# A change to a kernel

A Trainium2 kernel in Tile for eight cores. Each change is traced through the code before it is run; then its result is given, and at the end why.

## The inputs

From the reference program:

~~~python
D_MODEL = 1024
BATCH = 1
SEQ = 512
DEPTH = 2
CTX_LEN = 256
GRID_W = 64
HEAD_DIM = 64
FOURIER_W = 256
FOURIER_GROUPS = 4
ATTN_HEADS = 6
ATTN_KV_HEADS = 2
ATTN_GROUP = ATTN_HEADS // ATTN_KV_HEADS
ATTN_W = ATTN_HEADS * HEAD_DIM
KV_W = ATTN_KV_HEADS * HEAD_DIM
RWKV_HEADS = 6
RWKV_W = RWKV_HEADS * HEAD_DIM
MIX_W = FOURIER_W + ATTN_W + RWKV_W
WINDOW = 128
BLOCK = 128
ROPE_BASE = 10000.0
DECAY_LORA = 64
ICLR_LORA = 64
GATE_LORA = 128
CONV_W = 3
FFN_DIM = 2752
N_MOD = 9
NORM_EPS = 1e-6
GN_EPS = 64e-5
IN_WIDTHS = (FOURIER_W, ATTN_W, KV_W, KV_W, RWKV_W, RWKV_W, RWKV_W, DECAY_LORA, DECAY_LORA, ICLR_LORA, ICLR_LORA, GATE_LORA)
IN_W = FOURIER_W + ATTN_W + 2 * KV_W + 3 * RWKV_W + 2 * DECAY_LORA + 2 * ICLR_LORA + GATE_LORA
kernel_name = 'hybrid_fourier_swa_rwkv7_prefix_dit'
_drawn_inputs = setup_float32
def setup_float32(seed: int = 0) -> dict:
    key = jax.random.key(0)
    ks = jax.random.split(key, 32)
    L, D, F = DEPTH, D_MODEL, FFN_DIM
    f32 = jnp.float32
    def nrm(i, shape, scale):
        return jax.random.normal(ks[i], shape, f32) * scale
    return {
        'x': nrm(0, (BATCH, SEQ, D), 1.0),
        'c': nrm(1, (BATCH, D), 1.0),
        'ctx': nrm(2, (BATCH, CTX_LEN, D), 1.0),
        'c_ctx': nrm(3, (D,), 1.0),
        'mod_w': nrm(4, (L, D, N_MOD * D), 0.5 * D ** -0.5),
        'mod_b': nrm(5, (L, N_MOD * D), 0.02),
        'norm_g': 1.0 + nrm(6, (L, 6, D), 0.05),
        'ffn1_wi': nrm(7, (L, D, 2 * F), D ** -0.5),
        'ffn1_wo': nrm(8, (L, F, D), F ** -0.5),
        'mix_w_in': nrm(9, (L, D, IN_W), D ** -0.5),
        'mix_w_out': nrm(10, (L, MIX_W, D), MIX_W ** -0.5),
        'attn_sink': nrm(11, (L, ATTN_HEADS), 0.5),
        'rwkv_conv': nrm(12, (L, CONV_W, 3 * RWKV_W), 0.2).at[:, CONV_W // 2].add(1.0),
        'rwkv_w0': jax.random.uniform(ks[13], (L, 2, RWKV_W), f32, -6.0, 1.0),
        'rwkv_w2': nrm(14, (L, 2, DECAY_LORA, RWKV_W), 0.1),
        'rwkv_a0': nrm(15, (L, 2, RWKV_W), 0.5),
        'rwkv_a2': nrm(16, (L, 2, ICLR_LORA, RWKV_W), 0.5 * ICLR_LORA ** -0.5),
        'rwkv_g2': nrm(17, (L, GATE_LORA, RWKV_W), GATE_LORA ** -0.5),
        'rwkv_k_k': 0.85 + nrm(18, (L, RWKV_W), 0.05),
        'rwkv_k_a': 1.0 + nrm(19, (L, RWKV_W), 0.05),
        'rwkv_r_k': nrm(20, (L, RWKV_HEADS, HEAD_DIM), 0.1),
        'rwkv_ln_g': 1.0 + nrm(21, (L, RWKV_W), 0.05),
        'rwkv_ln_b': nrm(22, (L, RWKV_W), 0.02),
        'ffn2_wi': nrm(23, (L, D, 2 * F), D ** -0.5),
        'ffn2_wo': nrm(24, (L, F, D), F ** -0.5),
    }
def setup_float32(seed=0):
    import zlib
    import numpy as np
    out = dict(_drawn_inputs(seed))
    spreads = {}
    factors = {'attn_sink': 64.0,
     'rwkv_w2': 4.426,
     'rwkv_k_k': 15.117,
     'rwkv_k_a': 3.852,
     'rwkv_ln_g': 13.609,
     'rwkv_ln_b': 33.991}
    for name, (base, spread) in spreads.items():
        noise = np.random.default_rng([zlib.crc32(name.encode()), seed]).standard_normal(out[name].shape)
        drawn = base * np.exp(spread * noise) if base else spread * noise
        out[name] = jnp.asarray(drawn.astype(out[name].dtype))
    for name, factor in factors.items():
        out[name] = (out[name] * factor).astype(out[name].dtype)
    return out
def setup_inputs():
    return {k: jnp.asarray(v).astype(jnp.bfloat16) for k, v in setup_float32(0).items()}
~~~

## The kernel

This version passes the check below. Parts that the changes do not touch are left out, as marked.

~~~python
import numpy as np
import ml_dtypes
import concourse.bass as bass
from concourse import mybir
from concourse.kernels.custom_comms import mesh
F32 = mybir.dt.float32
BF = mybir.dt.bfloat16
ALU = mybir.AluOpType
ACT = mybir.ActivationFunctionType
AX = mybir.AxisListType
G8 = [list(range(8))]
AXES = ("core_a", "core_b", "hbm")
# ... lines 13 to 31 left out
def _consts():
# ... lines 33 to 39 left out
    st = [same & lt, same & lt.T]
# ... lines 41 to 62 left out
    pm = np.zeros((128, 128), np.float32)
# ... lines 64 to 66 left out
    rope = np.zeros((8, 128, 2, 2, 96), np.float32)
    for r in range(8):
        ang = np.zeros((128, 96))
        for dd in range(128):
            f = dd % 32
            if f < 16:
                ang[dd, :64] = r * inv[f]
            else:
                ang[dd, :64] = np.arange(64) * inv[f - 16]
        sg = np.where(d % 64 < 32, -1.0, 1.0)[:, None]
        co, si = np.cos(ang), np.sin(ang) * sg
# ... lines 78 to 90 stand in the diff
        ql = np.arange(64) + 64 * r
        qc = np.arange(32) + 32 * r
        for R in range(8):
            kl = np.arange(64) + 64 * R
            kc = np.arange(32) + 32 * R
            th = 2 * np.pi * ((kl[:, None] * ql[None]) % 512) / 512
            df[r, :64, R, 0:64] = np.cos(th) / np.sqrt(512)
            df[r, :64, R, 96:160] = np.sin(th) / np.sqrt(512)
            th = 2 * np.pi * ((kc[:, None] * qc[None]) % 256) / 256
            df[r, 64:, R, 64:96] = np.cos(th) / np.sqrt(256)
            df[r, 64:, R, 160:192] = np.sin(th) / np.sqrt(256)
    c["dft"] = _bf(df.astype(np.float32))
    f = np.arange(64)
    th = 2 * np.pi * ((f[:, None] * f[None]) % 64) / 64
    cd = np.zeros((128, 2, 128))
# ... lines 106 to 108 left out
    c["cd"] = _bf(cd.astype(np.float32))
# ... lines 110 to 122 left out
class _Kern:
    def __init__(self, tc, ins, outs):
        self.tc, self.nc, self.ins, self.outs = tc, tc.nc, ins, outs
        self.flip = 0
    def ps(self, shape, dt=F32, tag="ps"):
        return self.psum.tile(shape, dt, name=tag, tag=tag, bufs={"ps": 5, "at": 2, "atp": 1}[tag])
    def after(self, dma, inst):
        if inst is not None:
            self.tc.add_manual_dep(dma.ins, inst.ins.name, mybir.DependencyInfo(mybir.DependencyClass.Sync, mybir.DependencyReason.DATA), reason="pace")
        return dma
    def load(self, out, in_):
        d = self.nc.sync.dma_start(out=out, in_=in_)
        self.after(d, self.gate)
        return d
    def feed(self, inst, n=1):
        self.gate = inst
# ... lines 139 to 145 left out
    def copy(self, out, in_):
        self.flip ^= 1
        if self.flip:
            self.nc.scalar.copy(out, in_)
        else:
            self.nc.vector.tensor_copy(out, in_)
    def acopy(self, out, in_):
        self.nc.scalar.copy(out, in_)
    def vcopy(self, out, in_):
        self.nc.vector.tensor_copy(out, in_)
    def tt(self, out, a, b, op, eng=None):
        (eng or self.nc.vector).tensor_tensor(out=out, in0=a, in1=b, op=op)
    def stt(self, out, a, s, b, op0, op1):
        self.nc.vector.scalar_tensor_tensor(out=out, in0=a, scalar=s, in1=b, op0=op0, op1=op1)
    def mm(self, out, lhsT, rhs, start=True, stop=True):
        return self.nc.tensor.matmul(out, lhsT, rhs, start=start, stop=stop)
# ... lines 162 to 164 left out
        nc.scalar.activation(tmp, x, ACT.Exp, scale=-1.0)
        nc.scalar.activation(tmp, tmp, ACT.Ln, bias=self.b_one[0:n])
        nc.scalar.activation(out, tmp, ACT.Exp, scale=-1.0)
    def run(self):
        tc, nc, ins = self.tc, self.nc, self.ins
        self.gate = None
# ... lines 171 to 173 left out
        with tc.sbuf_pool(name="cst", bufs=1) as cst, tc.sbuf_pool(name="wts", bufs=2) as wts, \
# ... lines 175 to 178 left out
            with tc.sbuf_pool(name="ffnA", bufs=1, reuse_waits="tile") as p:
                self.rounds([self.ffn_in(0, 0, c, p) for c in range(3)])
                rest = self.ffn(0, 0, p, [], lambda c: self.chain(self.ffn_post(0, 0, c), self.mix_in(0, c)))
                self.drain(rest)
            self.mixer(0)
            with tc.sbuf_pool(name="ffnB", bufs=1, reuse_waits="tile") as p:
# ... lines 185 to 187 left out
                self.drain(rest)
            self.mixer(1)
            with tc.sbuf_pool(name="ffnC", bufs=1, reuse_waits="tile") as p:
                self.rounds([self.chain(self.mix_post(1, c), self.ffn_in(1, 1, c, p)) for c in range(2)])
                rest = self.ffn(1, 1, p, [], lambda c: self.chain(self.ffn_post(1, 1, c), self.final(c, p)))
                self.drain(rest)
# ... lines 194 to 198 left out
    def step(g):
        if g is not None:
            next(g, None)
    @staticmethod
    def drain(gens):
        for g in gens:
            for _ in g:
                pass
# ... lines 207 to 218 left out
    def setup(self):
        tc, nc, ins, cst = self.tc, self.nc, self.ins, self.cst
# ... lines 221 to 224 left out
        C = {}
        mpc = tc.sbuf_pool(name="modp", bufs=1)
        mp = mpc.__enter__()
# ... lines 228 to 249 left out
        self.C = C
        ld("ident")
        self.ident = C["ident"]
# ... lines 253 to 258 left out
        self.b_eps, self.b_gn, self.b_one = bia[:, 0:1], bia[:, 1:2], bia[:, 2:3]
# ... lines 260 to 266 left out
        self.RhT = cst.tile([128, 12, 96], BF, name="RhT")
        nc.gpsimd.memset(self.RhT[:], 0.0)
        self.xs = [cst.tile([128, 8, 32], F32, name="x%d" % c) for c in range(3)]
        pt = self.ps([128, 8, 96], BF)
        for k in range(8):
            nc.tensor.transpose(pt[:, k, :], xt[:, k * 128:(k + 1) * 128], self.ident[0:96, 0:96])
        for c in range(3):
            self.copy(self.xs[c][:], pt[:, :, 32 * c:32 * c + 32])
        pr = self.ps([128, 2, 128], BF)
        for i in range(2):
            nc.tensor.transpose(pr[:, i, :], rows[:, i, :], self.ident[:])
        rT = cst.tile([128, 2, 128], F32, name="rT")
        nc.vector.tensor_copy(rT[:], pr[:])
        self.gT = rT[:, 0, 0:96].rearrange("p (l g k) -> p l g k", l=2, g=6)
        self.mbT = rT[:, 1, 16:34].rearrange("p (l t) -> p l t", l=2)
        self.convT = rT[:, 1, 34:88].rearrange("p (l m) -> p l m", l=2)
        cT = rT[:, 1, 0:16]
        th = cst.tile([128, 16], F32, name="cth")
        self.sigmoid(th[:], cT, th[:])
        scT = self.scT = cst.tile([128, 8, 2], BF, name="scT")
        self.tt(scT[:].rearrange("p k c -> p c k"), th[:].rearrange("p (c k) -> p c k", c=2), cT.rearrange("p (c k) -> p c k", c=2), ALU.mult)
        self.modA = cst.tile([128, L, 3, 8, 2], F32, name="modA")
        self.modB = cst.tile([128, L, 3, 8, 2], F32, name="modB")
# ... lines 290 to 297 stand in the diff
        nc.gpsimd.memset(self.lw2[:], 0.0)
        self.la2 = cst.tile([128, 2, 384], BF, name="la2")
        nc.gpsimd.memset(self.la2[:], 0.0)
# ... lines 301 to 307 stand in the diff
        mpc.__exit__(None, None, None)
        self.ld, self.arrs = ld, arrs
    def mods(self, l, mw, stream):
# ... lines 311 to 318 stand in the diff
        self.msend = nc.vector.tensor_tensor(out=msend[:].rearrange("p (t c) -> p t c", c=2), in0=pm[:],
                                             in1=self.mbT[:, l, :].unsqueeze(2).to_broadcast([128, 9, 2]), op=ALU.add)
        mall = mp.tile([128, 8, 18], F32, name="mall")
        self.gather(mall[:], msend[:], stream)
        mv = mall[:].rearrange("p r f -> p (r f)").rearrange("p (i k c) -> p i k c", i=9, k=8)
        for j in range(3):
            gp = self.gT[:, l, 2 * j, :].unsqueeze(2).to_broadcast([128, 8, 2])
            gq = self.gT[:, l, 2 * j + 1, :].unsqueeze(2).to_broadcast([128, 8, 2])
            self.stt(self.modA[:, l, j], mv[:, 3 * j + 1], 1.0, gp, ALU.add, ALU.mult)
            nc.vector.tensor_copy(self.modB[:, l, j], mv[:, 3 * j])
            self.stt(self.modC[:, l, j], mv[:, 3 * j + 2], 0.5 if j != 1 else 1.0, gq, ALU.mult, ALU.mult)
    def rstd_of(self, c, pieces):
        nc, pool = self.nc, self.nrm
        sq = pool.tile([128, 8, 32], BF, name="nsq%d" % c, tag="nsq%d" % c)
        for k0, h in pieces:
            nc.scalar.activation(sq[:, k0:k0 + h.shape[1], :], h, ACT.Square)
        yield
# ... lines 336 to 352 left out
    def postnorm(self, l, j, c, pieces):
        x = self.xs[c]
        oc = self.nrm.tile([128, 8, 32], F32, name="noc%d" % c, tag="nxa%d" % c)
# ... lines 356 to 367 left out
    def load_ffn(self, l, which):
        nc, ins, pid = self.nc, self.ins, self.pid
        nm = "ffn1" if which == 0 else "ffn2"
# ... lines 371 to 389 left out
    def ffn(self, l, which, p, pend, make_tail):
        tc, nc, ins = self.tc, self.nc, self.ins
# ... lines 392 to 411 left out
        def W(c, d2s):
            for d2 in d2s:
                if d2 == 0:
                    send[c] = p.tile([128, 8, 8, 32], BF, name="send%d" % c)
                po = self.ps([128, 2, 8, 32], tag="at")
# ... lines 417 to 426 left out
        st = self.step
# ... lines 428 to 435 left out
        with tc.manual_schedule(engines={mybir.EngineType.PE}):
            if pend:
# ... lines 438 to 440 left out
                self.drain(pend)
# ... lines 442 to 445 left out
            if n == 3:
# ... lines 447 to 450 left out
                self.drain(t[0:1])
            else:
                st(t[0]); W(1, (0, 1)); st(t[0]); W(1, (2, 3)); st(t[0])
                self.drain(t[0:1])
        return t[1:]
    def ffn_post(self, l, which, c):
        po = self.ps([128, 8, 32])
# ... lines 458 to 461 left out
    def load_mix(self, l):
        src = self.ins["mix_w_in"][l].rearrange("(k p) f -> p k f", p=128)
        def w(k):
            if k == 0:
                self.w_in = self.wmix.tile([128, 8, IN_W], BF, name="w_in", offset=0)
            self.load(self.w_in[:, k], src[:, k])
        return [lambda k=k: w(k) for k in range(8)] + [lambda: self.load_mix_small(l)]
    def load_mix_small(self, l):
        nc, ins = self.nc, self.ins
        for z in range(2):
            self.load(self.lw2[64 * z:64 * z + 64, z, :], ins["rwkv_w2"][l, z])
            self.load(self.la2[64 * z:64 * z + 64, z, :], ins["rwkv_a2"][l, z])
        self.load(self.lb[0:1, 0, :], ins["rwkv_w0"][l:l + 1].rearrange("o z c -> o (z c)"))
        self.load(self.lb[0:1, 1, :], ins["rwkv_a0"][l:l + 1].rearrange("o z c -> o (z c)"))
        g2 = self.wmix.tile([128, 384], BF, name="g2", offset=55296)
        self.load(g2[:], ins["rwkv_g2"][l])
        pr = self.wmix.tile([96, 5, 384], BF, name="prow", offset=56064)
        for i, k in enumerate(("rwkv_k_k", "rwkv_k_a", "rwkv_r_k", "rwkv_ln_g", "rwkv_ln_b")):
            a = ins[k][l:l + 1]
# ... lines 481 to 490 stand in the diff
                                           in1=self.convT[:, l, :].unsqueeze(2).to_broadcast([128, 27, 128]), op=ALU.mult), self.gate)
        self.diag = diag
    def load_wout(self, l):
        wo = self.wmix.tile([128, 8, D], BF, name="w_out", offset=38912)
        src = self.ins["mix_w_out"][l].rearrange("(k p) f -> p k f", p=128)
        for kk in range(2):
            self.load(wo[:, 4 * kk:4 * kk + 4], src[:, 4 * kk:4 * kk + 4])
        self.w_out = wo
    def mixer(self, l):
        tc, nc, C = self.tc, self.nc, self.C
        ident = self.ident
        w = self.w_in
        with tc.sbuf_pool(name="mix%d" % l, bufs=1) as p:
            h = self.hm
            def proj(ps_ap, cols):
                for k in range(8):
                    self.mm(ps_ap, cols(k), h[:, k, 0:96], k == 0, k == 7)
# ... lines 508 to 510 left out
            ball = p.tile([128, 8, 32], BF, name="ball")
# ... lines 512 to 548 left out
            self.mm(pp[:].rearrange("p t q -> p (t q)"), C["perm"][:], qs[:].rearrange("p t q -> p (t q)"))
            qr = p.tile([128, 4, 96], F32, name="qr")
            t2 = p.tile([128, 4, 96], F32, name="qr2")
            rope = C["rope"]
            nc.gpsimd.tensor_tensor(out=qr[:, 0:3], in0=qs[:, 0:3], in1=rope[:, 0, 0:1, :].to_broadcast([128, 3, 96]), op=ALU.mult)
            nc.gpsimd.tensor_tensor(out=qr[:, 3:4], in0=qs[:, 3:4], in1=rope[:, 0, 1:2, :], op=ALU.mult)
            self.tt(t2[:, 0:3], pp[:, 0:3], rope[:, 1, 0:1, :].to_broadcast([128, 3, 96]), ALU.mult)
            self.tt(t2[:, 3:4], pp[:, 3:4], rope[:, 1, 1:2, :], ALU.mult)
            kT = p.tile([128, 96], BF, name="kTs")
            self.tt(kT[:], qr[:, 3], t2[:, 3], ALU.add)
            kall = p.tile([128, 8, 96], BF, name="kall")
            fvall = p.tile([96, 8, 384], BF, name="fvall")
            with tc.collective(replica_groups=G8, shared_outs=[kall[:], fvall[:]], sems=2, stream="kv") as cc:
                s2, s3 = cc.sems
                i2 = cc.remote_dma_broadcast_einops(kall[:], kT[:], remote_sem=s2, repeat="R p f -> S p R f")
                i3 = cc.remote_dma_broadcast_einops(fvall[:], fvs[:], remote_sem=s3, repeat="R p f -> S p R f")
# ... lines 565 to 592 stand in the diff
        pz = self.ps([128, 2, 192], tag="at")
        for ft in range(2):
            for R in range(8):
                self.mm(pz[:, ft, :], fvall[:, R, ft * 128:(ft + 1) * 128], C["dft"][:, R, :], R == 0, R == 7)
        cz = p.tile([128, 2, 192], BF, name="cz")
        nc.scalar.copy(cz[:], pz[:])
        py = self.ps([128, 2, 96], tag="at")
        for ft in range(2):
# ... lines 601 to 660 stand in the diff
        pl = self.ps([128, 3, 96])
        for i, o in enumerate((O_LW, O_LA, O_G)):
            proj(pl[:, i, :], lambda k, o=o: w[:, k, o:o + 128])
        lw_in = p.tile([128, 96], BF, name="lw_in")
        nc.scalar.activation(lw_in[:], pl[:, 0, :], ACT.Tanh)
        la_in = p.tile([128, 96], BF, name="la_in")
        nc.scalar.copy(la_in[:], pl[:, 1, :])
        tg = p.tile([128, 96], F32, name="lg_t")
        nc.scalar.activation(tg[:], pl[:, 2, :], ACT.Tanh, scale=0.5)
        lg_in = p.tile([128, 96], BF, name="lg_in")
        nc.vector.tensor_scalar(out=lg_in[:], in0=tg[:], scalar1=0.5, scalar2=0.5, op0=ALU.mult, op1=ALU.add)
        self.lo = (lw_in, la_in, lg_in)
    def lora_mid(self, p):
        nc = self.nc
        lw_in, la_in, lg_in = self.lo
# ... lines 676 to 688 left out
        cst = -0.5 * float(np.exp(-0.5))
# ... lines 690 to 692 left out
        gate = p.tile([96, 384], BF, name="gate")
        nc.scalar.copy(gate[:], pg[:])
        self.lo = (lw, at_, gate)
    def rwkv_decay(self, p, l):
        nc, C = self.nc, self.C
        pr = self.prow
        lw, at_, gate = self.lo
# ... lines 700 to 723 left out
        Dg = p.tile([128, 12, 64], F32, name="Dg")
# ... lines 725 to 742 left out
        self.dec = (Pin, Pex, naP, Pinv, naE, Pend, gate, Dg)
    def rwkv_conv(self, p, zp):
        tc, nc, C = self.tc, self.nc, self.C
        ident = self.ident
        id96 = ident[0:96, 0:96]
        pr = self.prow
        Pin, Pex, naP, mP, naE, mE, gate, Dg = self.dec
        diag = self.diag
        rkv = p.tile([96, 3, 384], BF, name="rkv")
        for q in (1, 0, 2):
            pc = self.ps([96, 384])
            for t3 in range(3):
                t = q * 3 + t3
                for j in range(3):
                    self.gate = self.mm(pc[0:64, t3 * 128:(t3 + 1) * 128], zp[:, t, j:j + 64], diag[:, j * 9 + t, :], j == 0, j == 2)
                for j in range(3):
# ... lines 759 to 764 stand in the diff
        id96 = ident[0:96, 0:96]
# ... lines 766 to 772 stand in the diff
        nc.scalar.activation(sq[:], kkr[:], ACT.Square)
        ss = p.tile([96, 6], F32, name="kkss")
        nc.vector.tensor_reduce(out=ss[:], in_=sq[:].rearrange("p (h d) -> p h d", h=6), axis=AX.X, op=ALU.add)
        nc.vector.tensor_scalar(out=ss[:], in0=ss[:], scalar1=1e-24, scalar2=None, op0=ALU.max)
        rn = p.tile([96, 6], F32, name="kkrn")
        nc.gpsimd.tensor_tensor(out=rn[:], in0=ss[:], in1=self.nhalf[0:96, 0:1].to_broadcast([96, 6]), op=ALU.pow)
        def v2(t):
            return t.rearrange("p (z c) -> p z c", z=2)
        def bz(t):
            return t.unsqueeze(1).to_broadcast([96, 2, 384])
        at = p.tile([96, 768], BF, name="at")
        rt = p.tile([96, 768], BF, name="rt")
        bt = p.tile([96, 768], BF, name="bt")
        kt = p.tile([96, 768], BF, name="kt")
        self.tt(v2(kt[:]), bz(k), v2(mP[:]), ALU.mult)
        self.tt(v2(rt[:]), bz(r), v2(Pin[:]), ALU.mult)
        kkn = p.tile([96, 384], BF, name="kkn")
        self.stt(kkn[:].rearrange("p (h d) -> p h d", h=6), kkr[:].rearrange("p (h d) -> p h d", h=6), -1.0,
                 rn[:].unsqueeze(2).to_broadcast([96, 6, 64]), ALU.mult, ALU.mult)
# ... lines 792 to 796 left out
        for src, dst in ((kt, kTt), (rt, 1), (at, 0), (bt, bT)):
            pt = self.ps([128, 6, 96], BF)
# ... lines 799 to 808 left out
        bend = p.tile([96, 768], BF, name="bend", tag="b")
        kend = p.tile([96, 768], BF, name="kend", tag="kd")
        self.tt(v2(bend[:]), bz(kkn[:]), v2(naE[:]), ALU.mult)
        self.tt(v2(kend[:]), bz(k), v2(mE[:]), ALU.mult)
        S = self.wmix.tile([96, 12, 4, 96], BF, name="S", offset=0)
        mk = C["mask"]
        for qi, lt in ((0, bT), (1, kTt)):
            for j in range(6):
                z = j // 3
                pc = self.ps([96, 2, 2, 96])
                self.mm(pc[:].rearrange("p e q t -> p e (q t)"), lt[:, j, :], arT[:, :, j, :])
                self.tt(S[:, 2 * j:2 * j + 2, 2 * qi, :], pc[:, :, 0, :], mk[:, z:z + 1, 0:96].to_broadcast([96, 2, 96]), ALU.mult)
                nc.scalar.copy(S[:, 2 * j:2 * j + 2, 2 * qi + 1, :], pc[:, :, 1, :])
        lev = C["lev"]
        def xt(nm, o):
            return self.wmix.tile([96, 12, 96], BF, name=nm, tag=nm, offset=o, bufs=2)
        def levmul(out, i, eng):
            for z in range(2):
                us = slice(6 * z, 6 * z + 6)
                r = eng.tensor_tensor(out=out[:, us, :], in0=S[:, us, 0, :], in1=lev[:, i, z:z + 1, :].to_broadcast([96, 6, 96]), op=ALU.mult)
            return r
        XT = xt("XT", 18432)
        levmul(XT, 0, nc.vector)
        self.tt(XT[:], XT[:], id96.unsqueeze(1).to_broadcast([96, 12, 96]), ALU.add)
        LTs = []
        for i in range(1, 6):
# ... lines 835 to 840 stand in the diff
            for u in range(6):
                nc.tensor.transpose(pt[:, u, :], XT[:, 6 * g + u, :], id96)
            self.copy(X[:, 6 * g:6 * g + 6, :], pt[:])
        LV = p.tile([96, 12, 64], BF, name="LV", tag="Pin")
        for i in range(1, 6):
            last = i == 5
            Gp = xt("Gp", 13824)
            XTn = xt("XT", 18432)
            Xn = None if last else xt("X", 23040)
            for g in range(3):
                us = slice(4 * g, 4 * g + 4)
                pc = self.ps([96, 4, 96])
                for u in range(4):
                    self.mm(pc[:, u, :], LTs[i - 1][:, 4 * g + u, :], X[:, 4 * g + u, :])
                self.tt(Gp[:, us, :], pc[:], id96.unsqueeze(1).to_broadcast([96, 4, 96]), ALU.add)
            for g in range(3):
                us = slice(4 * g, 4 * g + 4)
                if not last:
                    pa = self.ps([96, 4, 96])
                    for u in range(4):
                        self.mm(pa[:, u, :], XT[:, 4 * g + u, :], Gp[:, 4 * g + u, :])
                    self.acopy(Xn[:, us, :], pa[:])
                pb = self.ps([96, 4, 96])
                for u in range(4):
                    self.mm(pb[:, u, :], Gp[:, 4 * g + u, :], XT[:, 4 * g + u, :])
                if g == 1:
                    self.vcopy(XTn[:, us, :], pb[:])
                else:
                    self.acopy(XTn[:, us, :], pb[:])
            X, XT = Xn, XTn
            if i == 2:
                for g in range(2):
                    pc = self.ps([96, 6, 64])
# ... lines 874 to 879 stand in the diff
            for uu in range(4):
                u = 4 * g + uu
                self.mm(pc[:, uu, 0, :], XT[:, u, :], at[:, u * 64:u * 64 + 64])
                self.mm(pc[:, uu, 1, :], XT[:, u, :], LV[:, u, :])
            self.copy(WU[:, 4 * g:4 * g + 4], pc[:])
        mbs = self.mbs
        pcs = [self.ps([128, 3, 2, 64]) for _ in range(4)]
        for o, rs in ((slice(0, 64), slice(0, 64)), (slice(64, 128), slice(64, 96))):
            for zg in range(4):
                for hh in range(3):
                    hd = 3 * (zg % 2) + hh
                    u = 6 * (zg // 2) + hd
                    us = slice(u * 64, u * 64 + 64)
                    self.mm(pcs[zg][o, hh, 0, :], WU[rs, u, 0, :], bend[rs, us])
                    self.mm(pcs[zg][o, hh, 1, :], bend[rs, us], WU[rs, u, 1, :], True, False)
                    self.mm(pcs[zg][o, hh, 1, :], kend[rs, us], v[rs, hd * 64:hd * 64 + 64], False, True)
        for zg in range(4):
            z, g = zg // 2, zg % 2
            self.tt(mbs[:, 3 * g:3 * g + 3, z, 0:64], pcs[zg][:, :, 0, :], Dg[:, 6 * z + 3 * g:6 * z + 3 * g + 3, :], ALU.add)
# ... lines 899 to 915 stand in the diff
        for g in range(3):
            pc = self.ps([128, 4, 96])
            for uu in range(4):
                u = 4 * g + uu
                us = slice(u * 64, u * 64 + 64)
                for o, ts in ((slice(0, 64), slice(0, 64)), (slice(64, 128), slice(64, 96))):
                    self.mm(pc[o, uu, ts], WU[:, u, 0, :], S[:, u, 1, ts], True, False)
                    self.mm(pc[o, uu, ts], rt[:, us], ident[0:96, ts], False, True)
            nc.scalar.copy(RhT[0:64, 4 * g:4 * g + 4, 0:64], pc[0:64, :, 0:64])
            nc.scalar.copy(RhT[64:128, 4 * g:4 * g + 4, 64:96], pc[64:128, :, 64:96])
        ya = self.ya = self.ps([96, 384])
        for hd in range(6):
            hs = slice(hd * 64, hd * 64 + 64)
            for z in range(2):
                u = 6 * z + hd
                nc.tensor.matmul(ya[:, hs], S[:, u, 1, :], WU[:, u, 1, :], start=hd == 0 and z == 0, stop=False, skip_group_check=True)
                nc.tensor.matmul(ya[:, hs], S[:, u, 3, :], v[:, hs], start=False, stop=False, skip_group_check=True)
# ... lines 933 to 937 left out
        for i in range(15):
            ctx = i < 8
            ii = i % 8
            src = slice(64, 128) if ctx else slice(0, 64)
            dst = slice(64, 128) if i < 7 else slice(0, 64)
            for z in range(2):
                R = ii if z == 0 else 7 - ii
                Rn = (i + 1) % 8 if z == 0 else 7 - (i + 1) % 8
                pc = self.ps([128, 64])
                self.mm(pc[dst, :], ident[src, src], mv[src, R, z, 64:128], True, False)
                m = self.mm(pc[dst, :], mv[src, R, z, 0:64], Zs[src, R, z, :], False, True)
                nc.vector.tensor_copy(Zs[dst, Rn, z, :], pc[dst, :])
                if i == 0 and z == 0:
                    self.gate = m
            self.step(att)
        Zr = self.Zr = self.wmix.tile([128, 8, 128], BF, name="Zr", offset=36864)
        self.a2a(Zr[:], Zs[:].rearrange("p r z f -> p r (z f)"), "mb")
        self.drain([att])
    def bonus(self, p):
        nc = self.nc
        pr = self.prow
# ... lines 959 to 1007 stand in the diff
        nc.scalar.copy(mixT[:, 5:8, :], pt[:])
    def final(self, c, p):
        nc = self.nc
        xb = p.tile([128, 8, 32], BF, name="xb%d" % c)
        nc.vector.tensor_copy(xb[:], self.xs[c][:])
        pt = self.ps([32, 8, 128], BF)
        for k in range(8):
            nc.tensor.transpose(pt[:, k, :], xb[:, k, :], self.ident[:])
        xo = p.tile([32, 1024], BF, name="xo%d" % c)
        nc.scalar.copy(xo[:], pt[:].rearrange("p k f -> p (k f)"))
# ... lines 1018 to 1020 left out
        yield
~~~

## The check

Each version is built for the chip and then run in the instruction-level simulator with its race detector on. The run must end, and the outputs must be finite and agree with the reference within bounds. A version can fail by a data race, a semaphore race, a deadlock, NaN or inf, wrong values, a read of memory that it has not written, or a refusal by the build. The simulator fills memory that was never written with NaN and refuses most reads of bytes that still belong to an earlier tile. Tile gives a tile its slot at its first write; tiles of one tag take their slots in the order in which the code first writes them, while other ready work may be reordered; a deadlock over slots is found when the kernel is built.

## Change 1, to the kernel above

~~~diff
--- before.py
+++ after.py
@@ -78,13 +78,13 @@
         rope[r, :, 0, 0], rope[r, :, 0, 1] = co * 0.125, co
         rope[r, :, 1, 0], rope[r, :, 1, 1] = si * 0.125, si
     c["rope"] = rope
-    am = np.zeros((8, 96, 8, 96), np.float32)
+    am = np.zeros((8, 128, 8, 96), np.float32)
     for r in range(8):
         q = np.arange(64) + 64 * r
         for R in range(8):
             k = np.arange(64) + 64 * R
             am[r, :64, R, :64] = np.where(np.abs(q[:, None] - k[None]) <= 128, 0.0, -1e30)
-            am[r, 64:, R, :64] = -1e30
+        am[r, 64:] = am[r, :64]
     c["amask"] = _bf(am)
     df = np.zeros((8, 96, 8, 192), np.float64)
     for r in range(8):
@@ -290,8 +290,10 @@
         self.modC = cst.tile([128, L, 3, 8, 2], F32, name="modC")
         self.arT = cst.tile([128, 2, 6, 192], BF, name="arT")
         nc.gpsimd.memset(self.arT[:], 0.0)
-        self.qz = cst.tile([128, 2, 3, 96], BF, name="qz")
-        nc.gpsimd.memset(self.qz[:], 0.0)
+        self.qzl = cst.tile([128, 3, 2, 64], BF, name="qzl")
+        nc.gpsimd.memset(self.qzl[:], 0.0)
+        self.qzc = cst.tile([128, 2, 3, 32], BF, name="qzc")
+        nc.gpsimd.memset(self.qzc[:], 0.0)
         self.mbs = cst.tile([128, 8, 2, 128], BF, name="mbs")
         nc.gpsimd.memset(self.mbs[:], 0.0)
         self.lw2 = cst.tile([128, 2, 384], BF, name="lw2")
@@ -301,7 +303,7 @@
         self.lb = cst.tile([128, 2, 768], BF, name="lb")
         nc.gpsimd.memset(self.lb[:], 0.0)
         self.lq += self.load_ffn(0, 0)
-        self.mods(0, mp.tile([128, 8, 1152], BF, name="mw0"), "mods0")
+        self.drain([self.mods(0, mp.tile([128, 8, 1152], BF, name="mw0"), "mods0")])
         self.feed(None, 2)
         self.feed(self.msend, 3)
         self.gate = None
@@ -311,8 +313,11 @@
         nc, ins, mp = self.nc, self.ins, self.nrm
         for kk in range(4):
             self.load(mw[:, kk * 2:kk * 2 + 2, :], ins["mod_w"][l].rearrange("(k p) f -> p k f", p=128)[:, kk * 2:kk * 2 + 2, :])
+        yield
         pm = self.ps([128, 9, 2])
         for k in range(8):
+            if k == 4:
+                yield
             for t in range(9):
                 nc.tensor.matmul(pm[:, t, :], mw[:, k, t * 128:(t + 1) * 128], self.scT[:, k, :], start=k == 0 and t == 0, stop=k == 7, skip_group_check=True)
         msend = mp.tile([128, 18], F32, name="msend")
@@ -481,10 +486,13 @@
             if k == "rwkv_r_k":
                 a = a.rearrange("o h d -> o (h d)")
             self.load(pr[:, i, :], a.to_broadcast([96, 384]))
-        sk = self.wmix.tile([96, 6], BF, name="sink", offset=59904)
-        self.load(sk[:], ins["attn_sink"][l:l + 1].to_broadcast([96, 6]))
-        skf = self.wmix.tile([96, 6], F32, name="sinkf", offset=59936)
-        nc.vector.tensor_copy(skf[:], sk[:])
+        sk = self.wmix.tile([128, 6], BF, name="sink", offset=59904)
+        self.load(sk[:], ins["attn_sink"][l:l + 1].to_broadcast([128, 6]))
+        skf = self.wmix.tile([128, 5], F32, name="sinkf", offset=59936)
+        for e in range(2):
+            nc.gpsimd.tensor_copy(skf[64 * e:64 * e + 64, 0:3], sk[64 * e:64 * e + 64, e::2])
+        for t in range(3):
+            nc.gpsimd.tensor_copy(skf[32 * t:32 * t + 32, 3:5], sk[32 * t:32 * t + 32, t::3])
         self.g2, self.prow, self.sink = g2, pr, skf
         diag = self.wmix.tile([128, 27, 128], BF, name="diag", offset=38912)
         self.after(nc.gpsimd.tensor_tensor(out=diag[:], in0=self.ident[:].unsqueeze(1).to_broadcast([128, 27, 128]),
@@ -565,28 +573,38 @@
                 cc.wait_inc(s2, i2, acquire=[kall[:]])
                 cc.wait_inc(s3, i3, acquire=[fvall[:]])
             lo, hi = slice(0, 64), slice(64, 128)
-            self.tt(self.qz[lo, 0, 0:3:2], qr[lo, 0:2], t2[lo, 0:2], ALU.add)
-            self.tt(self.qz[lo, 0, 1], qr[hi, 0], t2[hi, 0], ALU.add)
-            self.tt(self.qz[hi, 1, 0:3:2], qr[hi, 1:3], t2[hi, 1:3], ALU.add)
-            self.tt(self.qz[hi, 1, 1], qr[lo, 2], t2[lo, 2], ALU.add)
+            ql, qc = self.qzl, self.qzc
+            for dl, dc, a, ts in ((ql[lo, 0:2, 0], qc[lo, 0, 0:3:2], lo, slice(0, 2)), (ql[lo, 0:1, 1], qc[lo, 0, 1:2], hi, slice(0, 1)),
+                                  (ql[hi, 1:3, 1], qc[hi, 1, 0:3:2], hi, slice(1, 3)), (ql[hi, 2:3, 0], qc[hi, 1, 1:2], lo, slice(2, 3))):
+                self.tt(dl, qr[a, ts, 0:64], t2[a, ts, 0:64], ALU.add)
+                if l == 0:
+                    self.tt(dc, qr[a, ts, 64:96], t2[a, ts, 64:96], ALU.add, nc.gpsimd)
             mixT = p.tile([128, 8, 96], BF, name="mixT")
             self.rwkv_a(p, l)
             self.fourier(p, fvall, mixT)
             with tc.manual_schedule(engines={mybir.EngineType.PE, mybir.EngineType.DVE, mybir.EngineType.Activation}):
-                self.rwkv_b(p, l, self.attention(p, kall, fvall, mixT))
-            self.bonus(p)
-            self.halves = [self.ps([128, 4, 96], tag="at") for i in range(2)]
-            self.out_proj(mixT, range(0, 5))
-            if l == 0:
-                self.mods(1, self.wmix.tile([128, 8, 1152], BF, name="mw1", offset=9216), "mods1")
-            self.rwkv_c(p, l, mixT)
-            self.out_proj(mixT, range(5, 8))
-    def out_proj(self, mixT, fts):
-        for i in range(2):
+                self.rwkv_wu(p)
+                self.rwkv_b(p, l, self.attention(p, l, kall, fvall, mixT))
+                self.halves = [self.ps([128, 4, 96], tag="at") for i in range(2)]
+                n = 96 if l == 0 else 64
+                self.out_proj(mixT, range(0, 5), (0,), n)
+                if l == 0:
+                    mods = self.mods(1, self.wmix.tile([128, 8, 1152], BF, name="mw1", offset=9216), "mods1")
+                    self.step(mods)
+                self.rwkv_ya()
+                self.out_proj(mixT, range(0, 5), (1,), n)
+                if l == 0:
+                    self.step(mods)
+                self.rwkv_c(p, l, mixT)
+                self.out_proj(mixT, range(5, 8), (0, 1), n)
+                if l == 0:
+                    self.drain([mods])
+    def out_proj(self, mixT, fts, halves, n):
+        for i in halves:
             for d4 in range(4):
                 dt = 4 * i + d4
                 for ft in fts:
-                    self.nc.tensor.matmul(self.halves[i][:, d4, :], self.w_out[:, ft, dt * 128:(dt + 1) * 128], mixT[:, ft, :],
+                    self.nc.tensor.matmul(self.halves[i][:, d4, 0:n], self.w_out[:, ft, dt * 128:(dt + 1) * 128], mixT[:, ft, 0:n],
                                           start=ft == 0 and d4 == 0, stop=ft == 7, skip_group_check=True)
     def fourier(self, p, fvall, mixT):
         nc, C = self.nc, self.C
@@ -601,60 +619,99 @@
             self.mm(py[:, ft, :], C["cd"][:, 0, :], cz[:, ft, 0:96], True, False)
             self.mm(py[:, ft, :], C["cd"][:, 1, :], cz[:, ft, 96:192], False, True)
         nc.scalar.copy(mixT[:, 0:2, :], py[:])
-    def attention(self, p, kall, fvall, mixT):
+    def attention(self, p, l, kall, fvall, mixT):
         nc, C = self.nc, self.C
-        id96 = self.ident[0:96, 0:96]
-        sm = p.tile([96, 6], F32, name="asm")
-        den = p.tile([96, 6], F32, name="aden")
-        po = self.ps([96, 6, 64], tag="atp")
+        ident = self.ident
+        po = self.ps([128, 512], tag="atp")
+        pol = po[:, 0:384].rearrange("p (j f) -> p j f", j=3)
+        poc = po[0:96, 384:512].rearrange("p (g f) -> p g f", g=2)
         am = C["amask"]
-        es = p.tile([96, 6], F32, name="aes")
-        ss, ee, mm_, eTs = {}, {}, {}, {}
-        def S(hh):
-            kv, t = hh // 3, hh % 3
-            s = ss[hh] = p.tile([96, 768], F32, name="asc", tag="t%d" % (1 + hh % 2))
-            mx = mm_[hh] = p.tile([96, 3], F32, name="amx", bufs=2)
+        nm = p.tile([128, 5], F32, name="anm")
+        sm = p.tile([128, 5], F32, name="asm")
+        es = p.tile([128, 5], F32, name="aes")
+        ee, eTs = {}, {}
+        for t in (nm, sm):
+            nc.gpsimd.memset(t[96:128, 3:5], 1.0)
+        def S(j):
+            s = p.tile([128, 768], F32, name="asc", tag="t%d" % (1 + j % 2))
+            mx = p.tile([128, 2], F32, name="amx", bufs=2)
             for i in range(2):
-                ps = self.ps([96, 384], tag="at")
-                self.mm(ps[:], self.qz[:, kv, t, :], kall[:, 4 * i:4 * i + 4, :].rearrange("p r t -> p (r t)"))
+                ps = self.ps([128, 384], tag="at")
+                self.mm(ps[:], self.qzl[:, j].rearrange("p e t -> p (e t)"), kall[:, 4 * i:4 * i + 4, :].rearrange("p r t -> p (r t)"))
                 nc.vector.tensor_tensor_reduce(out=s[:, i * 384:(i + 1) * 384], in0=ps[:], in1=am[:, 4 * i:4 * i + 4, :].rearrange("p r t -> p (r t)"),
-                                               scale=1.0, scalar=self.sink[:, hh:hh + 1] if i == 0 else mx[:, 0:1], op0=ALU.add, op1=ALU.max,
+                                               scale=1.0, scalar=self.sink[:, j:j + 1] if i == 0 else mx[:, 0:1], op0=ALU.add, op1=ALU.max,
                                                accum_out=mx[:, i:i + 1])
                 if i == 0:
                     yield
-            nc.vector.tensor_scalar(out=mx[:, 2:3], in0=mx[:, 1:2], scalar1=-1.0, scalar2=None, op0=ALU.mult)
-            e = ee[hh] = p.tile([96, 768], BF, name="aE", bufs=2)
-            nc.scalar.activation(e[:], s[:], ACT.Exp, bias=mx[:, 2:3], accum_out=sm[:, hh:hh + 1])
-            nc.scalar.activation(es[:, hh:hh + 1], self.sink[:, hh:hh + 1], ACT.Exp, bias=mx[:, 2:3])
+            nc.vector.tensor_scalar(out=nm[:, j:j + 1], in0=mx[:, 1:2], scalar1=-1.0, scalar2=None, op0=ALU.mult)
+            e = ee[j] = p.tile([128, 768], BF, name="aE", bufs=2)
+            nc.scalar.activation(e[:], s[:], ACT.Exp, bias=nm[:, j:j + 1], accum_out=sm[:, j:j + 1])
             yield
-        def T(hh):
+        def T(j):
+            pe = self.ps([96, 8, 128], BF)
+            for R in range(8):
+                nc.tensor.transpose(pe[:, R, :], ee[j][:, R * 96:(R + 1) * 96], ident[:])
+            eTs[j] = p.tile([96, 8, 128], BF, name="aET", bufs=2)
+            nc.scalar.copy(eTs[j][:], pe[:])
+            yield
+        def V(j):
+            a, b = ((0, 64), (0, 128), (64, 128))[j]
+            for R in range(8):
+                self.mm(pol[:, j, a:b], eTs[j][:, R, :], fvall[:, R, 256 + a:256 + b], R == 0, R == 7)
+            yield
+        def CS(g):
+            ps = self.ps([96, 256], tag="at")
+            self.mm(ps[:].rearrange("p (r t) -> p r t", r=8), self.qzc[:, g].rearrange("p e t -> p (e t)"), kall[:, :, 64:96])
+            mx = p.tile([96, 2], F32, name="acx", bufs=2)
+            nc.vector.tensor_reduce(out=mx[:, 0:1], in_=ps[:], axis=AX.X, op=ALU.max)
+            nc.vector.tensor_scalar(out=nm[0:96, 3 + g:4 + g], in0=mx[:, 0:1], scalar1=self.sink[0:96, 3 + g:4 + g], scalar2=-1.0, op0=ALU.max, op1=ALU.mult)
+            e = ee[3 + g] = p.tile([96, 256], BF, name="acE", tag=("ball", "halo0")[g])
+            nc.scalar.activation(e[:], ps[:], ACT.Exp, bias=nm[0:96, 3 + g:4 + g], accum_out=sm[0:96, 3 + g:4 + g])
+            yield
+        def CT(g):
             pe = self.ps([96, 8, 96], BF)
             for R in range(8):
-                nc.tensor.transpose(pe[:, R, :], ee[hh][:, R * 96:(R + 1) * 96], id96)
-            eTs[hh] = p.tile([96, 8, 96], BF, name="aET", bufs=2)
-            nc.scalar.copy(eTs[hh][:], pe[:])
+                nc.tensor.transpose(pe[64:96, R, :], ee[3 + g][:, R * 32:(R + 1) * 32], ident[0:96, 0:96])
+            eTs[3 + g] = p.tile([96, 8, 96], BF, name="acT", tag=("bt", "kt")[g])
+            nc.scalar.copy(eTs[3 + g][64:96], pe[64:96])
             yield
-        def V(hh):
-            kv = hh // 3
+        def CV(g):
             for R in range(8):
-                self.mm(po[:, hh, :], eTs[hh][:, R, :], fvall[:, R, 256 + 64 * kv:256 + 64 * kv + 64], R == 0, R == 7)
+                self.mm(poc[:, g, :], eTs[3 + g][64:96, R, :], fvall[64:96, R, 256 + 64 * g:320 + 64 * g], R == 0, R == 7)
             yield
-        yield from S(0)
-        yield from S(1)
-        for hh in range(6):
-            yield from T(hh)
-            if hh + 2 < 6:
-                yield from S(hh + 2)
-            yield from V(hh)
-        self.tt(den[:], sm[:], es[:], ALU.add)
-        rd = p.tile([96, 6], F32, name="ard")
-        nc.vector.reciprocal(rd[:], den[:])
-        o = p.tile([96, 384], BF, name="ao")
-        self.tt(o[:].rearrange("p (h d) -> p h d", h=6), po[:], rd[:].unsqueeze(2).to_broadcast([96, 6, 64]), ALU.mult)
-        pt = self.ps([128, 3, 96], BF, tag="at")
-        for t in range(3):
-            nc.tensor.transpose(pt[:, t, :], o[:, t * 128:(t + 1) * 128], id96)
-        nc.scalar.copy(mixT[:, 2:5, :], pt[:])
+        n = 5 if l == 0 else 3
+        order = [S(0), S(1), T(0), S(2), V(0), T(1), CS(0), V(1), T(2), CS(1), V(2), CT(0), CT(1), CV(0), CV(1)]
+        if l == 1:
+            order = [S(0), S(1), T(0), S(2), V(0), T(1), V(1), T(2), V(2)]
+        for g in order:
+            yield from g
+        self.tt(es[:, 0:n], self.sink[:, 0:n], nm[:, 0:n], ALU.add)
+        nc.scalar.activation(es[:, 0:n], es[:, 0:n], ACT.Exp)
+        self.tt(es[:, 0:n], es[:, 0:n], sm[:, 0:n], ALU.add)
+        rd = p.tile([128, 5], F32, name="ard")
+        nc.vector.reciprocal(rd[:, 0:n], es[:, 0:n])
+        yield
+        o = p.tile([128, 3, 64], BF, name="ao")
+        for a, j, hs, fs in ((0, 0, slice(0, 2), slice(0, 64)), (0, 2, slice(2, 3), slice(64, 128)),
+                             (64, 0, slice(0, 1), slice(0, 64)), (64, 1, slice(1, 3), slice(64, 128))):
+            k = hs.stop - hs.start
+            self.tt(o[a:a + 64, hs, :], pol[a:a + 64, hs, fs], rd[a:a + 64, hs].unsqueeze(2).to_broadcast([64, k, 64]), ALU.mult)
+        if l == 0:
+            oc = p.tile([96, 2, 64], BF, name="aoc")
+            self.tt(oc[:], poc, rd[0:96, 3:5].unsqueeze(2).to_broadcast([96, 2, 64]), ALU.mult)
+        yield
+        pt = self.ps([128, 3, 96], BF)
+        for e in range(2):
+            es_ = slice(64 * e, 64 * e + 64)
+            for j in range(3):
+                nc.tensor.transpose(pt[es_, j, 0:64], o[es_, j, :], ident[es_, es_])
+        if l == 0:
+            for hh in range(6):
+                g, t = hh // 3, hh % 3
+                ts = slice(32 * t, 32 * t + 32)
+                nc.tensor.transpose(pt[64 * (hh % 2):64 * (hh % 2) + 64, hh // 2, 64:96], oc[ts, g, :], ident[ts, ts])
+        q = 96 if l == 0 else 64
+        nc.scalar.copy(mixT[:, 2:5, 0:q], pt[:, :, 0:q])
     def lora_in(self, p, proj):
         nc = self.nc
         w = self.w_in
@@ -759,6 +816,12 @@
                     self.mm(pc[64:96, t3 * 128:(t3 + 1) * 128], zp[:, t, 66 + j:66 + j + 32], diag[:, j * 9 + t, :], j == 0, j == 2)
             nc.scalar.copy(rkv[:, q, :], pc[:])
         self.rkv = rkv
+        v = rkv[:, 2, :].rearrange("p (h d) -> p h d", h=6)
+        vm = p.tile([96, 6], F32, name="vm")
+        nc.vector.tensor_reduce(out=vm[:], in_=v, axis=AX.X, op=ALU.add)
+        nc.vector.tensor_scalar(out=vm[:], in0=vm[:], scalar1=1.0 / 64, scalar2=None, op0=ALU.mult)
+        vc = self.vc = p.tile([96, 384], BF, name="vc")
+        self.tt(vc[:].rearrange("p (h d) -> p h d", h=6), v, vm[:].unsqueeze(2).to_broadcast([96, 6, 64]), ALU.subtract, nc.gpsimd)
     def rwkv_a(self, p, l):
         tc, nc, C = self.tc, self.nc, self.C
         ident = self.ident
@@ -766,7 +829,7 @@
         pr = self.prow
         Pin, Pex, naP, mP, naE, mE, gate, Dg = self.dec
         rkv = self.rkv
-        r, k, v = rkv[:, 0, :], rkv[:, 1, :], rkv[:, 2, :]
+        r, k, v = rkv[:, 0, :], rkv[:, 1, :], self.vc
         kkr = p.tile([96, 384], F32, name="kkr")
         self.tt(kkr[:], k, pr[:, 0, :], ALU.mult)
         sq = p.tile([96, 384], F32, name="kksq")
@@ -835,6 +898,10 @@
             LT = p.tile([96, 12, 96], BF, name="LT%d" % i) if i in (3, 4) else xt("LT", 9216)
             LTs.append(LT)
             self.last_lt = levmul(LT, i, nc.vector if i == 1 else nc.gpsimd)
+        for q in (1, 3):
+            for z in range(2):
+                us = slice(6 * z, 6 * z + 6)
+                self.last_q = self.after(nc.gpsimd.tensor_tensor(out=S[:, us, q, :], in0=S[:, us, q, :], in1=mk[:, z:z + 1, 96:192].to_broadcast([96, 6, 96]), op=ALU.mult), self.last_lt)
         X = xt("X", 23040)
         for g in range(2):
             pt = self.ps([96, 6, 96], BF)
@@ -874,6 +941,13 @@
                     for u in range(6):
                         self.mm(pc[:, u, :], S[:, 6 * g + u, 2, :], v[:, u * 64:u * 64 + 64])
                     self.copy(LV[:, 6 * g:6 * g + 6, :], pc[:])
+        self.ra = (S, XT, at, LV, bend, kend, rt)
+        self.bonus(p)
+    def rwkv_wu(self, p):
+        nc = self.nc
+        S, XT, at, LV, bend, kend, rt = self.ra
+        v = self.vc
+        Dg = self.dec[7]
         WU = self.wmix.tile([96, 12, 2, 64], BF, name="WU", offset=27648)
         for g in range(3):
             pc = self.ps([96, 4, 2, 64])
@@ -899,17 +973,12 @@
             nc.scalar.copy(mbs[:, 3 * g:3 * g + 3, z, 64:128], pcs[zg][:, :, 1, :])
         mbr = self.wmix.tile([128, 8, 256], BF, name="mbr", offset=30720)
         self.a2a(mbr[:], mbs[:].rearrange("p s z f -> p s (z f)"), "mb")
-        self.rw = (S, WU, rt, rkv, mbr)
+        self.rw = (S, WU, rt, mbr)
     def rwkv_b(self, p, l, att):
         tc, nc, C = self.tc, self.nc, self.C
         ident = self.ident
-        S, WU, rt, rkv, mbr = self.rw
-        v = rkv[:, 2, :]
-        mk = C["mask"]
-        for q in (1, 3):
-            for z in range(2):
-                us = slice(6 * z, 6 * z + 6)
-                self.after(nc.gpsimd.tensor_tensor(out=S[:, us, q, :], in0=S[:, us, q, :], in1=mk[:, z:z + 1, 96:192].to_broadcast([96, 6, 96]), op=ALU.mult), self.last_lt)
+        S, WU, rt, mbr = self.rw
+        v = self.vc
         for _ in range(4):
             self.step(att)
         RhT = self.RhT
@@ -959,49 +1028,41 @@
         gate = self.dec[6]
         rkv = self.rkv
         r, k, v = rkv[:, 0, :], rkv[:, 1, :], rkv[:, 2, :]
+        eng = nc.gpsimd
         rk = p.tile([96, 384], F32, name="rk", tag="kkr")
-        self.tt(rk[:], r, k, ALU.mult)
-        self.tt(rk[:], rk[:], pr[:, 2, :], ALU.mult)
+        self.after(eng.tensor_tensor(out=rk[:], in0=r, in1=k, op=ALU.mult), self.last_q)
+        self.tt(rk[:], rk[:], pr[:, 2, :], ALU.mult, eng)
         rs = p.tile([96, 6], F32, name="rks")
         nc.vector.tensor_reduce(out=rs[:], in_=rk[:].rearrange("p (h d) -> p h d", h=6), axis=AX.X, op=ALU.add)
+        lg = p.tile([96, 384], F32, name="lgg", tag="qr2")
+        self.tt(lg[:], pr[:, 3, :], gate[:], ALU.mult, eng)
         bg = p.tile([96, 384], F32, name="bg", tag="qr")
-        self.tt(bg[:].rearrange("p (h d) -> p h d", h=6), v.rearrange("p (h d) -> p h d", h=6), rs[:].unsqueeze(2).to_broadcast([96, 6, 64]), ALU.mult)
-        self.tt(bg[:], bg[:], pr[:, 4, :], ALU.add)
-        self.tt(bg[:], bg[:], gate[:], ALU.mult)
-        lg = p.tile([96, 384], F32, name="lgg", tag="qr2")
-        self.tt(lg[:], pr[:, 3, :], gate[:], ALU.mult)
+        self.tt(bg[:].rearrange("p (h d) -> p h d", h=6), v.rearrange("p (h d) -> p h d", h=6), rs[:].unsqueeze(2).to_broadcast([96, 6, 64]), ALU.mult, eng)
+        self.tt(bg[:], bg[:], pr[:, 4, :], ALU.add, eng)
+        self.tt(bg[:], bg[:], gate[:], ALU.mult, eng)
         self.ro = (lg, bg)
-    def rwkv_c(self, p, l, mixT):
-        nc = self.nc
-        lg, bg = self.ro
-        ya, Zr = self.ya, self.Zr
-        id96 = self.ident[0:96, 0:96]
+    def rwkv_ya(self):
         for hd in range(6):
             hs = slice(hd * 64, hd * 64 + 64)
             for z in range(2):
                 u = 6 * z + hd
-                nc.tensor.matmul(ya[:, hs], self.RhT[:, u, :], Zr[:, hd, z * 64:z * 64 + 64], start=False, stop=z == 1, skip_group_check=True)
-        yv = ya[:].rearrange("p (h d) -> p h d", h=6)
-        def hb(t):
-            return t.unsqueeze(2).to_broadcast([96, 6, 64])
+                self.nc.tensor.matmul(self.ya[:, hs], self.RhT[:, u, :], self.Zr[:, hd, z * 64:z * 64 + 64], start=False, stop=z == 1, skip_group_check=True)
+    def rwkv_c(self, p, l, mixT):
+        nc = self.nc
+        lg, bg = self.ro
+        ya = self.ya
+        id96 = self.ident[0:96, 0:96]
         y2 = p.tile([96, 6, 64], F32, name="y2", tag="t1")
-        nc.scalar.activation(y2[:], yv, ACT.Square)
-        st = p.tile([96, 4, 6], F32, name="yst")
-        nc.vector.tensor_reduce(out=st[:, 0], in_=yv, axis=AX.X, op=ALU.add)
-        nc.vector.tensor_scalar(out=st[:, 1], in0=st[:, 0], scalar1=1.0 / 64, scalar2=None, op0=ALU.mult)
-        nc.vector.tensor_reduce(out=st[:, 2], in_=y2[:], axis=AX.X, op=ALU.add)
-        self.tt(st[:, 3], st[:, 1], st[:, 1], ALU.mult)
-        self.stt(st[:, 2], st[:, 2], 1.0 / 64, st[:, 3], ALU.mult, ALU.subtract)
-        nc.vector.tensor_scalar(out=st[:, 2], in0=st[:, 2], scalar1=0.0, scalar2=None, op0=ALU.max)
-        nc.scalar.activation(st[:, 2], st[:, 2], ACT.Ln, bias=self.b_gn[0:96])
-        nc.scalar.activation(st[:, 3], st[:, 2], ACT.Exp, scale=-0.5)
+        nc.scalar.activation(y2[:].rearrange("p h d -> p (h d)"), ya[:], ACT.Square)
         y = p.tile([96, 6, 64], F32, name="y", tag="kksq")
-        yf = y[:].rearrange("p h d -> p (h d)")
-        self.tt(y[:], yv, hb(st[:, 1]), ALU.subtract)
-        self.tt(yf, yf, lg[:], ALU.mult)
-        self.tt(y[:], y[:], hb(st[:, 3]), ALU.mult)
+        self.tt(y[:].rearrange("p h d -> p (h d)"), ya[:], lg[:], ALU.mult)
+        st = p.tile([96, 3, 6], F32, name="yst")
+        nc.vector.tensor_reduce(out=st[:, 0], in_=y2[:], axis=AX.X, op=ALU.add)
+        nc.scalar.activation(st[:, 1], st[:, 0], ACT.Ln, bias=self.b_gn[0:96], scale=1.0 / 64)
+        nc.scalar.activation(st[:, 2], st[:, 1], ACT.Exp, scale=-0.5)
+        self.tt(y[:], y[:], st[:, 2].unsqueeze(2).to_broadcast([96, 6, 64]), ALU.mult)
         o = p.tile([96, 384], BF, name="yo")
-        self.tt(o[:], yf, bg[:], ALU.add)
+        self.tt(o[:], y[:].rearrange("p h d -> p (h d)"), bg[:], ALU.add)
         pt = self.ps([128, 3, 96], BF)
         for t in range(3):
             nc.tensor.transpose(pt[:, t, :], o[:, t * 128:(t + 1) * 128], id96)
~~~

### Trace

1. The hunks, in order.
 - `amask` grows to 128 rows, the second 64 copying the first.
 - `qz` becomes `qzl` [128,3,2,64] and `qzc` [128,2,3,32], both memset.
 - `mods` becomes a generator with two yields, drained in `setup`.
 - `sink` becomes [128,6], and `sinkf` becomes [128,5] filled by five GpSimd copies.
 - The mixer fills `ql`/`qc`, splits off `rwkv_wu` and `rwkv_ya`, and interleaves `out_proj` by half and by `n`.
 - Attention is rewritten by head pair: banks `atp`, `at`, `ps`; tags `ball`, `halo0`, `bt`, `kt`, `t1`, `t2`.
 - `rwkv_conv` makes `vc`, the mean-free v. The mask of S moves into `rwkv_a`. `bonus` moves to GpSimd. `rwkv_c` drops the mean.

2. Mask. `am[r, 64:] = am[r, :64]` assigns [64,8,96] to [64,8,96]. Context keys (columns 64:96) stay 0. Row 64e+q of the pair tile is query q of head 2j+e, so both halves need the same mask. This closes.

3. Query packing. Projection tile t holds head 2t on partitions 0:64 and head 2t+1 on 64:128; kv is head//3.
 - `ql[lo, 0:2, 0]` takes heads 0 and 2 from lo, t 0:2.
 - `ql[lo, 0:1, 1]` takes head 1 from hi, t 0.
 - `ql[hi, 1:3, 1]` takes heads 3 and 5 from hi, t 1:3.
 - `ql[hi, 2:3, 0]` takes head 4 from lo, t 2.

 The `qc` targets agree: g0 t 0,2 are heads 0,2; g0 t1 is head 1; g1 t 0,2 are heads 3,5; g1 t1 is head 4. Shapes are [64,k,64] and [64,k,32]. Unwritten halves are the zeros of the memsets. Two SBUF inputs of one instruction share the start `a`. The GpSimd form with output lo and inputs hi is an open point: the Trainium skill does not say whether that engine may shift partitions here.

4. `mods`. In `setup` the generator is drained, so `self.msend` exists before `self.feed(self.msend, 3)`. In layer 0 it is stepped (loads), stepped (k 0..3) and drained (the rest). `pm` then holds one `ps` buffer, `ya` another and the `rwkv_c` transpose a third, of five. No exhaustion appears.

5. Sink fill, run by hand. For e=0,1, `skf[64 * e:64 * e + 64, 0:3]` receives heads e, e+2, e+4: partitions 0:128 of columns 0:3 are full. For t=0,1,2, `skf[32 * t:32 * t + 32, 3:5]` receives heads t, t+3 on partitions 0:32, 32:64 and 64:96. Partitions 96:128 of columns 3:5 receive nothing. The hunk prints every line from the tile's creation to `self.sink = ... skf`; no memset is among them. Does any reader touch those bytes?

6. Readers of `self.sink`.
 - `S(j)` uses `self.sink[:, j:j + 1]`, j 0..2: written.
 - `CS(g)` uses `self.sink[0:96, 3 + g:4 + g]`: written.
 - The tail has `self.tt(es[:, 0:n], self.sink[:, 0:n], nm[:, 0:n], ALU.add)`. In layer 0, `n = 5 if l == 0 else 3` gives 5, so the VectorE add reads [128,5] of `sinkf`, including partitions 96:128 of columns 3:4 and 4:5: 32 × 2 words that nothing wrote.

7. Is the gap covered elsewhere? `for t in (nm, sm): nc.gpsimd.memset(t[96:128, 3:5], 1.0)` covers `nm` and `sm`, the other two operands with the same hole, but not the sink tile. `sinkf` is a fresh `wmix` tile at byte 59936, so those words are either never-written memory (NaN) or bytes of an earlier tile; whichever earlier user there was is in lines left out, and both cases are improper reads. The result reaches `es[96:128, 3:5]`, then Exp, the add and the reciprocal, and stops: `rd` is consumed as `rd[a:a + 64, hs]` with hs inside 0:3 and `rd[0:96, 3:5]`. The outputs would stay finite; the read itself is the fault. No order of instructions avoids it, because there is no writer at all.

8. PSUM of `po`. `pol` takes words 0:384 and `poc` 384:512 of one 2 KiB bank. Each V and CV group issues its 8 matmuls without a yield between them, so no other `start` on this bank falls inside a group; a later `start` clears bits, not data, as the Trainium skill's PSUM page says. V(0) fills columns 0:64, V(1) 0:128, V(2) 64:128. The four output slices read (j 0,1; 0:64), (j 2; 64:128), (j 0; 0:64) and (j 1,2; 64:128), all written.

9. Context path. `CT` writes `pe[64:96, R, :]` from [96,32] blocks and copies the same partitions. `CV` multiplies partitions 64:96 on both sides, K=32. Row 32t+q of `poc` is head 3g+t, matching sink columns 3:5 and the closing transposes `oc[ts, g, :]`.

10. Closing transposes. `oc[ts, g, :]` comes from row tiles 0, 32 and 64 into one `ps` bank: hh=0 (rows 0:32) and hh=2 (rows 64:96) both write partitions 0:64 of it. The Trainium skill's PSUM page warns that different row tiles must not write one bank × quadrant at the same time, and the TensorE queue alone does not prevent that. This is a possible collision, dependent on timing, and it comes after the sink read in the data chain: `oc` needs `rd`, which needs `es`.

11. Tags and values. `acT` reuses `bt`/`kt` at 1536 bytes each, after `bend`, `kend` and the transposes have read them. `bg` and `lgg` reuse `qr`/`qr2` after the query adds earlier in the code. `acE` needs 512 bytes, the size of `ball`. `halves` takes both `at` buffers after the attention generator is drained, and the generator's last transpose now uses `ps`.

 The mean of y over a head is zero when v is mean-free, since each state's value columns are linear in v; `y2` times 1/64 is then the variance. `bonus` still uses the uncentred v from `rkv`. This algebra closes.

12. Weighing. The certain fault is the layer-0 add over `self.sink[:, 0:5]`, reading partitions 96:128 of columns 3:5 with no writer. The row-tile overlap of step 10 is only possible and is met later; the GpSimd partition shift is unsettled. The unwritten words probably hold NaN, so a NaN along the way is a second name for the same event. The forecast is a failure by a read of unwritten memory at the end of layer 0's attention.

Verdict before the run: it reads memory that it has not written, or goes out of bounds (chance of passing: 6 in 100).

### Result

The version read memory that it had not written, or went out of bounds.

~~~text
concourse.bass_interp.WorkerFailure: Worker process crashed during simulation: 1 (exit code 1), 2 (exit code 1), 3 (exit code 1), 4 (exit code 1), 5 (exit code 1), 6 (exit code 1), 7 (exit code 1), 8 (exit code 1)
Worker 1 raised RuntimeError: Attempt to read data for sbuf tensor sinkf_562 (id: 68) accessed memory that's partially uninitialized
(The other workers' errors are in this exception's `raised`, and on stderr.)
~~~

## Trying a fix

Steps 5 to 7 found this: worker 1's `sinkf_562` is `skf`, whose partitions 96:128 of columns 3:5 no instruction writes, and layer 0's [128,5] add reads them. A repair can write those 64 words, as the memset over `nm` and `sm` does.

~~~diff
--- before.py
+++ after.py
@@ -494,4 +494,5 @@
         for t in range(3):
             nc.gpsimd.tensor_copy(skf[32 * t:32 * t + 32, 3:5], sk[32 * t:32 * t + 32, t::3])
+        nc.gpsimd.memset(skf[96:128, 3:5], 0.0)
         self.g2, self.prow, self.sink = g2, pr, skf
         diag = self.wmix.tile([128, 27, 128], BF, name="diag", offset=38912)
~~~

The copies and the memset together cover all 128 by 5 words, and the padding stays finite: 0 plus 1, Exp, plus 1, reciprocal. The memset follows the copies, so the order of first writes in `wmix` stays and no space is added. The remaining risk is a fault hidden behind this read, in the closing transposes, the reused tags `ball` and `halo0`, the split `mods` or layer 1. A pass is more likely than not. Chance of passing: 71 in 100.

The patched version failed with a data race.

~~~text
concourse.bass_interp.WorkerRaceCondition: Worker process crashed during simulation: 1 (exit code 1), 2 (exit code 1), 3 (exit code 1), 4 (exit code 1), 5 (exit code 1), 6 (exit code 1), 7 (exit code 1), 8 (exit code 1)
Worker 1 raised bass_rust.PsumBankConflict: PSUM bank conflict (core 0): PE WRITE(ps_2246) and the earlier PE WRITE(ps_2246) both use PSUM bank 3, partitions 0-31, and nothing orders them: the earlier instruction is PE instruction #2362 and engine PE is only synchronized with PE instructions through #2348. PSUM collision: two Tensor Engine matmuls from different row tiles (stationary operands at SBUF partitions 0 and 64, tiling mode 32x64) write the same PSUM bank quadrant (partitions 0-63 and 0-63) without ordering. The PE array runs different row tiles of one tiling mode concurrently; on trn [cut]
[cut]
~~~

### A second try, on top of the first

The first try cured the unwritten read, and the run then reached the collision that step 10 named as possible. `ps_2246` is `pt` of attention: in the cut message, stationary partitions 0 and 64 in mode 32x64 are `oc[ts, g, :]` for `hh=0` and `hh=2`. Both write partitions 0:64 of bank 3 with only queue order between them. Change 1 set this off with its 32-row transposes; `hh=4` and, on partitions 64:128, `hh=1, 3, 5` repeat it. A repair can keep different row tiles out of one bank quadrant. Full-height products with identity columns do so: `oc` over 96 rows times `ident[0:96, ts]` selects the same 32 rows. The `o` transposes take the same form over 128 rows. Matmul output needs an F32 `pt`, still one bank, whereas a tile per row tile would take more `ps` buffers.

~~~diff
--- before.py
+++ after.py
@@ -702,14 +702,14 @@
             self.tt(oc[:], poc, rd[0:96, 3:5].unsqueeze(2).to_broadcast([96, 2, 64]), ALU.mult)
         yield
-        pt = self.ps([128, 3, 96], BF)
+        pt = self.ps([128, 3, 96])
         for e in range(2):
             es_ = slice(64 * e, 64 * e + 64)
             for j in range(3):
-                nc.tensor.transpose(pt[es_, j, 0:64], o[es_, j, :], ident[es_, es_])
+                self.mm(pt[es_, j, 0:64], o[:, j, :], ident[:, es_])
         if l == 0:
             for hh in range(6):
                 g, t = hh // 3, hh % 3
                 ts = slice(32 * t, 32 * t + 32)
-                nc.tensor.transpose(pt[64 * (hh % 2):64 * (hh % 2) + 64, hh // 2, 64:96], oc[ts, g, :], ident[ts, ts])
+                self.mm(pt[64 * (hh % 2):64 * (hh % 2) + 64, hh // 2, 64:96], oc[:, g, :], ident[0:96, ts])
         q = 96 if l == 0 else 64
         nc.scalar.copy(mixT[:, 2:5, 0:q], pt[:, :, 0:q])
~~~

Every writer of `pt` now starts at partition 0 and spans the array's full height, so no two row tiles meet. Each output is one value times 1 plus finite zeros, as all rows of `o` and `oc` are written, and the copy to bf16 is exact. `pt` takes 1152 of 2048 bytes and no further buffer. What remains is a fault hidden behind this one, in the reused tags, the `mods` gather or layer 1, which has not yet been seen to run. Chance of passing: 73 in 100.

The patched version passed the check.

The run confirms both patches: the read and the collision are gone. The patched version was not run on a chip. The last patch cures the collision and adds no wait; it gives up the 32-row and 64-row transposes and a bf16 `pt`. In its forecast "spans the array's full height" is false of `oc[:, g, :]`, which spans 96 of 128 rows. The `o` transposes did not collide with each other, since `e=0` and `e=1` write different quadrants. They are rewritten because `pt` is now F32, and a transpose writes its input's dtype; no run tested that hunk alone.

## Why change 1 failed

The rule that decides the first failure comes from the check: a VectorE read that touches never-written bytes stops the run. Before the change `sinkf` was [96, 6] and one whole-tile copy filled it.

The memset mainly satisfies the checker: nothing consumes `rd[96:128, 3:5]`. Each partition is its own lane, as the Trainium skill's VectorE page says, and the adds, the Exp and the reciprocal go element by element, so stale words on a chip would stay in columns 3:5 of partitions 96:128, which are discarded; columns 0:3 of those partitions are used.

The second failure rests on another rule, from the Trainium skill's PSUM page: two TensorE writes from different row tiles of one tiling mode may not meet in one bank × quadrant. Tile leaves them to queue order, which does not keep them apart. Before the change the closing transposes took 96 rows of `o` each, so all of them started at row 0.

The trace in hindsight. The forecast named the first failure and its real cause; steps 5 and 6 decided it. Step 7 rightly saw the words go no further than `rd`, and the message settles its choice in favour of unwritten bytes.

Step 10 held the second fault. Its weighing as only possible was too mild for the check, which reported the overlap as soon as the first fault was gone.

On recount, one part of step 11 is false: `bend` and `kend` do not read `bt` and `kt`. The printed lines make `bend` from `kkn` and `naE`, and `kend` from `k` and `mE`; the printed reader of `bt` and `kt` is the loop over `(kt, kTt)` and `(bt, bT)`, whose body is partly left out. The slip does not bear on either failure, and the patched version keeps the same reuse of tags.

The patches leave the GpSimd partition shift of step 3 as it was and the patched version passed, so the check accepts it; what the chip does with it is not settled here.

To carry over. When tiles are repacked so that some columns fill fewer partitions than others, check each later whole-tile read against every operand's writers; here two operands had their hole filled and the third did not. When the repacking also slices a matmul's or transpose's input by partitions, check which row tiles then write each PSUM bank × quadrant.
